# A change to a kernel

A Trainium2 kernel in Tile. Each change is traced through the code before it is run; then its result is given, and at the end why.

## The inputs

From the reference program:

~~~python
D_MODEL = 2048
BATCH = 1
SEQ = 512
DEPTH = 1
D_MIX = D_MODEL
D_SGU = D_MIX // 2
D_NA = D_MIX - D_SGU
SGU_CHUNK = 128
SGU_GROUP = 128
SGU_GROUPS = D_SGU // SGU_GROUP
NA_HEAD_DIM = 64
NA_HEADS = D_NA // NA_HEAD_DIM
GRID_W = 64
NA_KH_MAX = 8
NA_KW = 16
NA_QC = 16
NA_KC = NA_QC + NA_KW
IN_SPLITS = (D_SGU, 2 * D_SGU, 3 * D_SGU, 3 * D_SGU + D_NA, 3 * D_SGU + 2 * D_NA, 3 * D_SGU + 3 * D_NA)
D_IN = 3 * D_SGU + 4 * D_NA
DEEPNORM_ALPHA = (2 * DEPTH) ** 0.25
DEEPNORM_BETA = (8 * DEPTH) ** -0.25
ADA_SCALE = 0.1
LN_EPS = 1e-5
kernel_name = "hybrid_sgu_natten_deepnorm_adaln"
_first_inputs = setup_inputs
_narrow_inputs = setup_inputs
_drawn_inputs = setup_inputs
def setup_inputs(seed: int = 0) -> dict:
    key = jax.random.key(seed)
    ks = jax.random.split(key, 14)
    f32 = jnp.float32
    n = lambda k, s: jax.random.normal(k, s, f32)
    return {
        "x": n(ks[0], (BATCH, SEQ, D_MODEL)),
        "c": n(ks[1], (BATCH, D_MODEL)),
        "w_ada": n(ks[2], (DEPTH, D_MODEL, 3 * D_MODEL)) * (D_MODEL ** -0.5) * ADA_SCALE,
        "b_ada": n(ks[3], (DEPTH, 3 * D_MODEL)) * 0.01,
        "w_in": n(ks[4], (DEPTH, D_MODEL, D_IN)) * (D_MODEL ** -0.5),
        "sgu_norm_g": 1.0 + 0.02 * n(ks[5], (DEPTH, D_SGU)),
        "sgu_norm_b": 0.02 * n(ks[6], (DEPTH, D_SGU)),
        "w_spatial": n(ks[7], (DEPTH, SGU_GROUPS, SGU_CHUNK, SGU_CHUNK)) * (SGU_CHUNK ** -0.5),
        "b_spatial": 1.0 + 0.02 * n(ks[8], (DEPTH, SGU_GROUPS, SGU_CHUNK)),
        "rpb": 0.1 * n(ks[9], (DEPTH, NA_HEADS, 2 * NA_KH_MAX - 1, 2 * NA_KW - 1)),
        "w_out": n(ks[10], (DEPTH, D_MIX, D_MODEL)) * (D_MIX ** -0.5) * DEEPNORM_BETA,
        "ln_g": 1.0 + 0.02 * n(ks[11], (DEPTH, D_MODEL)),
        "ln_b": 0.02 * n(ks[12], (DEPTH, D_MODEL)),
    }
def setup_inputs(seed=0):
    import zlib
    import numpy as np
    out = dict(_first_inputs(seed))
    spreads = {}
    factors = {'b_ada': 8.0,
     'sgu_norm_g': 8.0,
     'sgu_norm_b': 8.0,
     'b_spatial': 8.0,
     'rpb': 8.0,
     'ln_g': 2.905,
     'ln_b': 2.906}
    for name, (base, spread) in spreads.items():
        noise = np.random.default_rng([zlib.crc32(name.encode()), seed]).standard_normal(out[name].shape)
        drawn = base * np.exp(spread * noise) if base else spread * noise
        out[name] = __import__('jax').numpy.asarray(drawn.astype(out[name].dtype))
    for name, factor in factors.items():
        out[name] = (out[name] * factor).astype(out[name].dtype)
    return out
def setup_inputs(seed=0):
    out = dict(_narrow_inputs(seed))
    wider = {'sgu_norm_g': 5.23,
     'sgu_norm_b': 5.03,
     'b_spatial': 5.85,
     'rpb': 4.42,
     'ln_g': 3.27,
     'ln_b': 3.27}
    for name, times in wider.items():
        mean = out[name].mean()
        out[name] = (mean + times * (out[name] - mean)).astype(out[name].dtype)
    return out
def setup_inputs(seed=0):
    import zlib
    import numpy as np
    out = dict(_drawn_inputs(seed))
    spreads = {}
    factors = {}
    for name, (base, spread) in spreads.items():
        noise = np.random.default_rng([zlib.crc32(name.encode()), seed]).standard_normal(out[name].shape)
        drawn = base * np.exp(spread * noise) if base else spread * noise
        out[name] = __import__('jax').numpy.asarray(drawn.astype(out[name].dtype))
    for name, factor in factors.items():
        out[name] = (out[name] * factor).astype(out[name].dtype)
    return out
~~~

## The kernel

This version passes the check below.

~~~python
from contextlib import ExitStack
from itertools import chain
import concourse.bass as bass
import concourse.tile as tile
from concourse import mybir
from concourse.masks import make_identity
from concourse._compat import with_exitstack
F32 = mybir.dt.float32
F32R = mybir.dt.float32r
AF = mybir.ActivationFunctionType
ALU = mybir.AluOpType
AX = mybir.AxisListType
PSUM = bass.MemoryType.PSUM
P = 128
D = 2048
T = 512
NK = D // P
NT = T // P
ALPHA = 2.0 ** 0.25
EPS = 1e-5
DH = 64
RPB_LEN = 512
COL_U, COL_V, COL_ZA = 0, 1024, 2048
COL_Q, COL_K, COL_VB, COL_ZB = 3072, 4096, 5120, 6144
RAW = 4
RAWG = 2
ADA = 7
SETS = 3
V, U, ZA, VZ0, KQ0 = range(5)
SEGMENTS = [([0], [VZ0, V, U, ZA, KQ0]), ([1], [VZ0, V, U, ZA, KQ0]), ([2], [VZ0, V, U, ZA, KQ0]), ([3], [VZ0, V, U, ZA, KQ0]),
            ([4, 5], [VZ0, V, U, ZA, KQ0]), ([6, 7], [KQ0, U, V, VZ0, ZA])]
BEFORE_LAST = 5 * 6
FIRST_GATE = 56
AHEAD, PER_PAIR = 16, 16
LASTS = [1, 1, 0, 0, 0, 0, 1, 1]
PACE_FIRST = (1.7, 24)
PACES = [(1.05, 1), (1.2, 3.15), (1.2, 3.3), (1.2, 3.15)]
PACE_GATE = (1.6, 2)
PIECES = [768, 512, 512, 256]
QUERIES = [(0, 192), (64, 320), (192, 448), (320, 512)]
SLOTS = [0, 192, 448, 704, 896]
def run(main, side, pace=1, start=0, finish=True):
    for i, _ in enumerate(main):
        if i >= start:
            for _ in range(int((i - start + 1) / pace) - int((i - start) / pace)):
                next(side, None)
    for _ in side if finish else ():
        pass
@with_exitstack
def hybrid_kernel(ctx: ExitStack, tc: tile.TileContext, x, c, w_ada, b_ada_cols, b_gate, w_in,
                  sgu_g, sgu_b, w_sp, b_sp, rpb, band_mask, w_out, ln_g, ln_b, out):
    nc = tc.nc
    pin = tc.keep_in_program_order
    const = ctx.enter_context(tc.tile_pool(name="const", bufs=1))
    wst = ctx.enter_context(tc.tile_pool(name="wst", bufs=3))
    ps_m = ctx.enter_context(tc.tile_pool(name="ps_m", bufs=4, space=PSUM))
    ps_x = ExitStack()
    ps_a = ps_x.enter_context(tc.tile_pool(name="ps_a", bufs=1, space=PSUM))
    rings = {"x": [ps_x.enter_context(tc.tile_pool(name="ps_x", bufs=2, space=PSUM))], "m": [ps_m]}
    turn = [0]
    def bank(ring="x"):
        turn[0] += ring == "m"
        pool = rings[ring][turn[0] % 5 == 0 if len(rings[ring]) > 1 else 0]
        return pool.tile([P, T], F32, name="ps" + ring, tag=ring)
    x_v = x.rearrange("(n p) d -> n p d", p=P)
    out_v = out.rearrange("(n p) d -> n p d", p=P)
    w_in_v = w_in.rearrange("(k p) n -> p k n", p=P)
    w_out_v = w_out.rearrange("(k p) n -> p k n", p=P)
    w_ada_v = w_ada.rearrange("(k p) n -> p k n", p=P)
    c_sb = const.tile([P, NK], F32, name="c_sb")
    nc.sync.dma_start(out=c_sb, in_=c)
    bada = const.tile([P, 2, NK], F32, name="bada")
    nc.scalar.dma_start(out=bada, in_=b_ada_cols.rearrange("p (s k) -> p s k", s=2))
    nc.vector.tensor_scalar(out=bada[:, 1, :], in0=bada[:, 1, :], scalar1=1.0, scalar2=None, op0=ALU.add)
    ones = const.tile([P, P], F32R, name="ones")
    nc.vector.memset(ones.bitcast(F32), 1.0)
    one = ones.bitcast(F32)[:, 0:1]
    gb = const.tile([P, 2, 8], F32, name="gb")
    nc.scalar.dma_start(out=gb[:, 0, :], in_=sgu_g)
    nc.scalar.dma_start(out=gb[:, 1, :], in_=sgu_b)
    mask = const.tile([P, 160], F32, name="mask")
    nc.scalar.dma_start(out=mask, in_=band_mask)
    nc.scalar.activation(out=c_sb, in_=c_sb, func=AF.Silu)
    ident = const.tile([P, P], F32, name="ident")
    make_identity(nc, ident)
    mhalf = const.tile([P, 16], F32, name="mhalf")
    nc.vector.memset(mhalf, -0.5)
    h_hi = const.tile([P, NK, T], F32R, name="h_hi")
    h_lo = const.tile([P, NK, T], F32R, name="h_lo")
    gate1 = const.tile([P, D], F32, name="gate1")
    def tok(t):
        return slice(t * P, (t + 1) * P)
    def rsqrt_var(var, n, rstd):
        t = wst.tile([P, n], F32, name="vareps", tag="vareps", bufs=2)
        nc.vector.tensor_scalar(out=t, in0=var, scalar1=EPS, scalar2=None, op0=ALU.add)
        nc.gpsimd.tensor_tensor(out=rstd, in0=t, in1=mhalf[:, :n], op=ALU.pow)
    plan = []
    loaded = []
    ready = []
    at = [0, 0]
    ada_before, ada_tiles, ada_load = [], [], [None]
    hold = [None]
    depth = [SETS]
    def plan_group(src, pieces, ks, lo):
        for k0 in ks:
            plan.append((src, k0, pieces, lo))
    def gate_part(step):
        return step // 2, slice((step % 2) * 1024, (step % 2 + 1) * 1024)
    def pump():
        while True:
            gate = at[0] < len(plan) and isinstance(plan[at[0]], int)
            room = (RAWG if gate else RAW - 1) - sum(g == gate for g, _ in loaded)
            w_room = at[0] < len(plan) and room > 0
            a_room = bool(ada_before) and len(ada_tiles) < ADA
            if a_room and (ada_before[0] <= at[0] or not w_room):
                ada_load[0](ada_tiles)
                ada_before.pop(0)
            elif w_room and (not ada_before or ada_before[0] > at[0]):
                load_w()
            else:
                return
    def load_w():
        what = plan[at[0]]
        at[0] += 1
        if isinstance(what, int):
            j, cs = gate_part(what)
            raw = hold[0].tile([P, 1024], F32, name="rawg", tag="rawg", bufs=RAWG)
            nc.sync.dma_start(out=raw, in_=w_ada_v[:, j, 2 * D + cs.start:2 * D + cs.stop])
        else:
            src, k0, pieces, _ = what
            raw = wst.tile([P, 1024], F32, name="raw", tag="raw", bufs=RAW)
            o = 0
            for c0, w in pieces:
                nc.sync.dma_start(out=raw[:, o:o + 2 * w].rearrange("p (k w) -> p k w", k=2), in_=src[:, k0:k0 + 2, c0:c0 + w])
                o += 2 * w
        loaded.append((isinstance(what, int), raw))
    def split_w():
        pump()
        if not loaded:
            load_w()
        what = plan[at[1]]
        at[1] += 1
        raw = loaded.pop(0)[1]
        if isinstance(what, int):
            j, cs = gate_part(what)
            pin(nc.vector.scalar_tensor_tensor(out=gate1[:, cs], in0=raw, scalar=c_sb[:, j:j + 1], in1=gate1[:, cs],
                                               op0=ALU.mult, op1=ALU.add))
            return
        src, k0, pieces, lo = what
        shape = [P, 1024]
        if src is w_out_v and pieces[0][0] >= T:
            c0, w = pieces[0]
            half = raw.rearrange("p (k w) -> p k w", k=2)
            nc.vector.tensor_tensor(out=half, in0=half, in1=gate1[:, c0:c0 + w].rearrange("p (o w) -> p o w", o=1).to_broadcast([P, 2, w]), op=ALU.mult)
        if len(plan) - 6 < at[1] <= len(plan) - 2:
            hi = hold[0].tile(shape, F32R, name="khi", tag="khi", bufs=4)
            low = hold[0].tile(shape, F32R, name="klo", tag="klo", bufs=4)
        else:
            if at[1] <= BEFORE_LAST and at[1] % (SETS + 1) == 0:
                hi, low = [hold[0].tile(shape, F32R, name=n, tag="extra", bufs=2) for n in ("xhi", "xlo")]
            else:
                hi = wst.tile(shape, F32R, name="whi", tag="whi", bufs=SETS)
                low = wst.tile(shape, F32R, name="wlo", tag="wlo", bufs=SETS)
        nc.scalar.copy(out=hi, in_=raw)
        eng = nc.gpsimd if lo == "pool" else nc.vector
        eng.tensor_tensor(out=low, in0=raw, in1=hi.bitcast(F32), op=ALU.subtract)
        ready.append((hi, low, k0, [w for _, w in pieces]))
    def split_halves():
        chunks = []
        for n in range(4):
            if n < 2:
                pump()
                _, k0, pieces, _ = plan[at[1]]
                at[1] += 1
                raw = loaded.pop(0)[1]
                hi, low = [wst.tile([P, 1024], F32R, name=name, tag=name, bufs=SETS) for name in ("whi", "wlo")]
                chunks.append((raw, hi, low, k0, [w for _, w in pieces]))
            raw, hi, low, k0, widths = chunks[n % 2]
            raw_k, hi_k, low_k = [t.rearrange("p (c k w) -> p k c w", k=2, w=widths[0])[:, n // 2] for t in (raw, hi, low)]
            pin(nc.scalar.copy(out=hi_k, in_=raw_k))
            pin(nc.gpsimd.tensor_tensor(out=low_k, in0=raw_k, in1=hi_k.bitcast(F32), op=ALU.subtract))
            if n >= 2:
                ready.append((hi, low, k0, widths))
            yield
    def next_ws(n):
        while at[1] < len(plan) and len(ready) < depth[0] + (at[1] < BEFORE_LAST):
            split_w()
        return [ready.pop(0) for _ in range(n)]
    def next_w():
        return next_ws(1)[0]
    def mm3(ps, wl, i, kl, chan_major, first, last, part=slice(0, T), of=lambda i: slice(i, T, 4)):
        hi, lo, k0, widths = wl
        kk = k0 + kl
        col, o = i * P if chan_major else part.start, 0
        for w in widths:
            if col < w:
                break
            col, o = col - w, o + 2 * w
        cs = slice(o + kl * w + col, o + kl * w + (col + P if chan_major else part.stop))
        if chan_major:
            trip = ((hi[:, cs], h_hi[:, kk, :]), (hi[:, cs], h_lo[:, kk, :]), (lo[:, cs], h_hi[:, kk, :]))
        else:
            t_hi, t_lo = h_hi[:, kk, of(i)], h_lo[:, kk, of(i)]
            trip = ((t_hi, hi[:, cs]), (t_hi, lo[:, cs]), (t_lo, hi[:, cs]))
        for j, (a, b) in enumerate(trip):
            nc.tensor.matmul(ps, lhsT=a, rhs=b, start=first and j == 0, stop=last and j == 2)
    def mm_vz(ps, wl, i, kl, first, last):
        if i >= 2:
            mm3(ps, wl, i, kl, True, first, last)
            return
        hi, lo, k0, (w, _) = wl
        cs = slice(kl * w, (kl + 1) * w)
        for t in range(2):
            a_hi, a_lo = [h[:, k0 + kl, tok(2 * i + t)] for h in (h_hi, h_lo)]
            for j, (a, b) in enumerate(((a_hi, hi), (a_hi, lo), (a_lo, hi))):
                nc.tensor.matmul(ps[:, t * w:(t + 1) * w], lhsT=a, rhs=b[:, cs], start=first and t == 0 and j == 0,
                                 stop=last and t == 1 and j == 2)
    def project(kind, evac):
        pss = [bank("m") for _ in range(4)]
        for ch in range(8):
            wl = next_w()
            for i in range(4):
                for kl in range(2):
                    ends = ch + kl == 0, ch == 7 and kl == 1
                    if kind == "vz":
                        mm_vz(pss[i], wl, i, kl, *ends)
                    else:
                        mm3(pss[i], wl, i, kl, kind == "c", *ends)
                if ch == 7:
                    evac(i, pss[i])
                yield
    KQS = [[(COL_K + q * 256, 256), (COL_Q + q * 256, 256)] for q in range(4)]
    VZS = [[(COL_VB + q * 256, 256), (COL_ZB + q * 256, 256)] for q in range(4)]
    EVEN = list(range(0, NK, 2))
    firsts = {V: [(COL_V, 512)], U: [(COL_U, 512)], ZA: [(COL_ZA, 512)], VZ0: VZS[0], KQ0: KQS[0]}
    for pairs, order in SEGMENTS:
        for q in order:
            plan_group(w_in_v, firsts[q], [2 * pair for pair in pairs], "pool")
    for q in range(1, 4):
        for pieces in (VZS[q], KQS[q]):
            for k in EVEN:
                plan_group(w_in_v, pieces, [k], "pool" if k == 12 else "dve")
    for col in (COL_V, COL_U, COL_ZA):
        plan_group(w_in_v, [(col + 512, 512)], EVEN, "dve")
    for step in range(32):
        plan.insert(FIRST_GATE + (step // 2) * 5 + 3 * (step % 2), step)
    for cg in range(4):
        plan_group(w_out_v, [(cg * 512, 512)], [8, 10, 12, 14, 0, 2, 4, 6], "dve")
    ya = ctx.enter_context(tc.tile_pool(name="ya", bufs=1))
    y_a0 = ya.tile([P, 4, T], F32, name="y_a0")
    y_a0 = [y_a0[:, i, :] for i in range(4)]
    res = []
    def vz_products(wl, last, evac=None):
        for i in range(4):
            for kl in range(2):
                mm_vz(res[i], wl, i, kl, False, last and kl == 1)
            if last:
                evac(i, res[i])
            yield
    mid = ExitStack()
    spool = mid.enter_context(tc.tile_pool(name="spool", bufs=1))
    def room(i, dtype=F32):
        return spool.tile([P, 1024], dtype, name="s", tag=f"s{i}")
    def four(*rooms):
        return [t[:, i * T:(i + 1) * T] for t in map(room, rooms) for i in range(2)]
    acc_v = four(0, 1)
    acc_z = four(2, 3)
    yb = mid.enter_context(tc.tile_pool(name="yb", bufs=1))
    y_b = [[t[:, i, :] for i in range(4)] for t in [yb.tile([P, 4, T], F32, name=f"y_b{i}") for i in range(2)]]
    accs = {V: (acc_v, False), U: (y_a0, True), ZA: (acc_z, True), KQ0: (y_b[1], True)}
    scratch = [gate1[:, i * T:(i + 1) * T] for i in range(4)]
    with tc.tile_pool(name="ph1", bufs=1) as ph1:
        hold[0] = ph1
        ada_groups = [(0, 1), (1, 1)] + [(k, 2) for k in EVEN[1:]]
        ada_plan = [(k0, nk, j0, 4 // nk) for k0, nk in ada_groups for j0 in range(0, NK, 4 // nk)]
        ada_at = [0]
        def load_ada(tiles):
            k0, nk, j0, step = ada_plan[ada_at[0]]
            ada_at[0] += 1
            w = nk * P
            wt = ph1.tile([P, step, 2, w], F32, name="wada", tag="ada", bufs=ADA)
            for s in range(2):
                nc.sync.dma_start(out=wt[:, :, s, :],
                                  in_=w_ada_v[:, j0:j0 + step, s * D + k0 * P:s * D + k0 * P + w])
            tiles.append(wt)
        ada_load[0] = load_ada
        for k0, nk in ada_groups:
            ada_before += [2 if k0 == 1 else 5 * k0 // 2 - 2 * (k0 > 2)] * (4 * nk)
        def ada_next():
            if not ada_tiles:
                pump()
            return ada_tiles.pop(0)
        modc = ph1.tile([P, 2, NK], F32, name="modc")
        zeros = h_lo[:, NK - 1, :P]
        nc.vector.memset(zeros.bitcast(F32), 0.0)
        xt = ph1.tile([P, NT, D], F32, name="xt")
        acc_ps = [ps_a.tile([P, T], F32, name=f"ada{i}") for i in range(2)]
        def ada_both(kk, rows):
            acc = acc_ps[0][:, :2 * P].rearrange("p (s w) -> p s w", s=2)
            even = scratch[0][:, :2 * P].rearrange("p (s w) -> p s w", s=2)
            pc = acc_ps[1][:, T - 2:]
            for j0 in range(0, NK, 4):
                wt = ada_next()
                for j in range(j0, j0 + 4):
                    cj = c_sb[:, j:j + 1]
                    if j % 4 in rows:
                        for s in range(2):
                            pin(nc.tensor.matmul(pc[:, s:s + 1], lhsT=wt[:, j - j0, s, :], rhs=cj, start=j == rows[0] and s == 0,
                                                 stop=False, skip_group_check=True))
                    elif j == 0:
                        nc.vector.tensor_scalar(out=acc, in0=wt[:, j - j0], scalar1=cj, scalar2=None, op0=ALU.mult)
                    else:
                        nc.vector.scalar_tensor_tensor(out=even if j == NK - 2 else acc, in0=wt[:, j - j0], scalar=cj, in1=acc,
                                                       op0=ALU.mult, op1=ALU.add)
                pump()
                yield
            for s in range(2):
                pin(nc.tensor.matmul(pc[:, s:s + 1], lhsT=even[:, s, :], rhs=one, start=False, stop=s == 1, skip_group_check=True))
            nc.vector.tensor_tensor(out=modc[:, :, kk:kk + 1], in0=pc.rearrange("p (s k) -> p s k", s=2), in1=bada[:, :, kk:kk + 1], op=ALU.add)
            yield
        def ada_vector(k0, nk, before=()):
            w, step = nk * P, 4 // nk
            even, both = [t[:, :2 * w].rearrange("p (s w) -> p s w", s=2) for t in scratch[:2]]
            accs = [t[:, :2 * w].rearrange("p (s w) -> p s w", s=2) for t in acc_ps]
            for j0 in range(0, NK, step):
                wt = ada_next()
                for j in range(j0, j0 + step):
                    cj, acc = c_sb[:, j:j + 1], accs[j % 2]
                    if j < 2:
                        nc.vector.tensor_scalar(out=acc, in0=wt[:, j - j0], scalar1=cj, scalar2=None, op0=ALU.mult)
                    else:
                        nc.vector.scalar_tensor_tensor(out=even if j == NK - 2 else acc, in0=wt[:, j - j0], scalar=cj, in1=acc,
                                                       op0=ALU.mult, op1=ALU.add)
                pump()
                yield
                if j0 == 2 * (k0 > 4):
                    yield from before
            nc.vector.tensor_tensor(out=both, in0=accs[1], in1=even, op=ALU.add)
        def ada_end(k0, nk):
            pc = acc_ps[0][:, T - 2:] if nk == 1 else bank()[:, :4]
            pc = pc.rearrange("p (s k) -> p s k", s=2)
            for s in range(2):
                for i in range(nk):
                    nc.tensor.matmul(pc[:, s, i:i + 1], lhsT=scratch[1][:, (nk * s + i) * P:(nk * s + i + 1) * P], rhs=one, start=True, stop=True)
            nc.vector.tensor_tensor(out=modc[:, :, k0:k0 + nk], in0=pc, in1=bada[:, :, k0:k0 + nk], op=ALU.add)
            yield
            for kk in range(k0, k0 + nk):
                make_h(kk, nk == 1)
                yield
        def make_h(kk, direct=False):
            xn = xt[:, :, kk * P:(kk + 1) * P]
            h_hi_k, h_lo_k = [h[:, kk, :].rearrange("p (n k) -> p n k", n=NT) for h in (h_hi, h_lo)]
            sc, bi = modc[:, 1, kk:kk + 1], modc[:, 0, kk:kk + 1]
            if direct:
                nc.scalar.activation(out=h_hi_k, in_=xn, func=AF.Identity, scale=sc, bias=bi)
                xn, x_k = scratch[2].rearrange("p (n k) -> p n k", n=NT), xn
                pin(nc.vector.tensor_scalar(out=xn, in0=x_k, scalar1=sc, scalar2=bi, op0=ALU.mult, op1=ALU.add))
            else:
                nc.scalar.activation(out=xn, in_=xn, func=AF.Identity, scale=sc, bias=bi)
                nc.scalar.copy(out=h_hi_k, in_=xn)
            nc.vector.tensor_tensor(out=h_lo_k, in0=xn, in1=h_hi_k.bitcast(F32), op=ALU.subtract)
        def prepare():
            for kk, rows in ((0, (1, 3)), (1, (3,))):
                yield from ada_both(kk, rows)
                make_h(kk, True)
                yield
            before = iter(())
            for k0 in EVEN[1:]:
                yield from ada_vector(k0, 2, before)
                yield
                before = ada_end(k0, 2)
            yield from before
        prep = prepare()
        def advance(n):
            for _ in range(n):
                next(prep, None)
        mv = ph1.tile([P, NT, 2], F32, name="mv")
        rstd = ph1.tile([P, NT], F32, name="rstd")
        for n in range(NT):
            for i in range(0, D, 1024):
                nc.sync.dma_start(out=xt[:, n, i:i + 1024], in_=x_v[n][:, i:i + 1024])
        def statistics(n):
            st = ph1.tile([P, 4, 6], F32, name="st", tag="st", bufs=2)
            for i in range(4):
                nc.vector.bn_stats(out=st[:, i, :], in_=xt[:, n, i * T:(i + 1) * T])
            nc.vector.bn_aggr(out=mv[:, n, :], in_=st)
            nc.vector.tensor_scalar(out=mv[:, n, 0:1], in0=mv[:, n, 0:1], scalar1=-1.0, scalar2=None, op0=ALU.mult)
            nc.vector.tensor_scalar(out=mv[:, n, 1:2], in0=mv[:, n, 1:2], scalar1=EPS, scalar2=None, op0=ALU.add)
        def inverse(n):
            nc.gpsimd.tensor_tensor(out=rstd[:, n:n + 1], in0=mv[:, n, 1:2], in1=mhalf[:, 0:1], op=ALU.pow)
        def normalise(n):
            xn = xt[:, n, :]
            for q in range(4):
                cs = slice(q * T, (q + 1) * T)
                eng = nc.vector if n >= 2 and q % 2 == 0 else nc.gpsimd
                pin(eng.tensor_scalar(out=xn[:, cs], in0=xn[:, cs], scalar1=mv[:, n, 0:1], scalar2=rstd[:, n:n + 1],
                                      op0=ALU.add, op1=ALU.mult))
                pt = bank("m").rearrange("p (i k) -> p i k", i=4)
                for i in range(4):
                    nc.tensor.transpose(pt[:, i, :], xn[:, q * T + i * P:q * T + (i + 1) * P], ident)
                nc.scalar.copy(out=xn[:, cs].rearrange("p (i k) -> p i k", i=4), in_=pt)
                yield
        for n in range(NT):
            statistics(n)
            if n:
                for _ in normalise(n - 1):
                    pass
            inverse(n)
        lasts = normalise(NT - 1)
        for what in LASTS:
            next(prep if what else lasts, None)
        halves = split_halves()
        for what in (0, 1, 0, 1, 0, 0):
            next(prep if what else halves)
        res += [bank("m") for _ in range(4)]
        turn[0] = 4
        def sum_evac(q, i, ps, seg):
            acc = accs[q][0][i]
            if seg == 0:
                nc.scalar.copy(out=acc, in_=ps)
            elif q == ZA and seg < 4:
                part = scratch[2 + i % 2]
                nc.scalar.copy(out=part, in_=ps)
                nc.gpsimd.tensor_tensor(out=acc, in0=part, in1=acc, op=ALU.add)
            else:
                nc.vector.tensor_tensor(out=acc, in0=ps, in1=acc, op=ALU.add)
        def sums(q, wls, i, seg):
            ps = bank()
            for n, wl in enumerate(wls):
                for kl in range(2):
                    mm3(ps, wl, i, kl, accs[q][1], n + kl == 0, n == len(wls) - 1 and kl == 1)
                if n < len(wls) - 1:
                    yield
            sum_evac(q, i, ps, seg)
            yield
        def first_segment():
            wz, wv = next_ws(2)
            for i in range(4):
                mm_vz(res[i], wz, i, 0, True, False)
            two = [bank() for _ in range(2)]
            for i in range(2):
                mm3(two[i], wv, i, 0, False, True, False)
            for steps, n in ((4, 3), (1, 5), (1, 0)):
                advance(steps)
                for _ in range(n):
                    pin(nc.tensor.matmul(res[0], lhsT=zeros, rhs=h_hi[:, 0, :], start=False, stop=False))
            for i in range(4):
                mm_vz(res[i], wz, i, 1, False, False)
            yield
            for i in range(2):
                mm3(two[i], wv, i, 1, False, False, True)
                sum_evac(V, i, two[i], 0)
                yield
            for i in range(2, 4):
                yield from sums(V, [wv], i, 0)
            for q in SEGMENTS[0][1][2:]:
                wls = next_ws(1)
                for i in range(4):
                    yield from sums(q, wls, i, 0)
        def segment(s):
            pairs, order = SEGMENTS[s]
            for q in order:
                if q == VZ0:
                    for _ in pairs:
                        yield from vz_products(next_w(), False)
                else:
                    wls = next_ws(len(pairs))
                    for i in range(4):
                        yield from sums(q, wls, i, s)
        steps, taken, total = 0, 0, 12 * (len(EVEN) - 1)
        for s in range(len(SEGMENTS) - 1):
            for _ in (segment(s) if s else first_segment()):
                steps += 1
                at_least = steps * 14 / AHEAD if steps <= AHEAD else 14 + (steps - AHEAD) * 12 / PER_PAIR
                while taken < min(total, int(at_least)):
                    advance(1)
                    taken += 1
        advance(total)
    ps_x.close()
    ps_x = ExitStack()
    rings["x"][0] = ps_x.enter_context(tc.tile_pool(name="ps_x1", bufs=4, space=PSUM))
    def sgu(half, v, y, wsT, bs, sv):
        hs = slice(half * 512, (half + 1) * 512)
        flat = wsT
        wsT, bs, sv = [t.rearrange("p (g q) -> p g q", g=4) for t in (wsT, bs, sv)]
        nc.scalar.dma_start(out=wsT, in_=w_sp[:, half * 4:(half + 1) * 4, :])
        nc.scalar.dma_start(out=bs, in_=b_sp[:, hs].rearrange("o (g p) -> o g p", g=4).to_broadcast([P, 4, P]))
        for n in range(4):
            mvs = wst.tile([P, 4, 2], F32, name="mvs", tag="mvs", bufs=2)
            rs = wst.tile([P, 4], F32, name="rss", tag="rss", bufs=2)
            st = wst.tile([P, 4, 6], F32, name="sts", tag="sts", bufs=2)
            for g in range(4):
                nc.vector.bn_stats(out=st[:, g, :], in_=v[n][:, tok(g)])
                nc.vector.bn_aggr(out=mvs[:, g, :], in_=st[:, g, :])
            rsqrt_var(mvs[:, :, 1], 4, rs)
            yield
            for g in range(4):
                nc.vector.tensor_scalar(out=v[n][:, tok(g)], in0=v[n][:, tok(g)], scalar1=mvs[:, g, 0:1],
                                        scalar2=rs[:, g:g + 1], op0=ALU.subtract, op1=ALU.mult)
            yield
        ps = bank()
        nc.tensor.matmul(ps, lhsT=ones.bitcast(F32), rhs=flat, start=True, stop=True)
        for g in range(4):
            nc.vector.scalar_tensor_tensor(out=bs[:, g, :], in0=ps[:, tok(g)], scalar=gb[:, 1, half * 4 + g:half * 4 + g + 1], in1=bs[:, g, :],
                                           op0=ALU.mult, op1=ALU.add)
        yield
        for g in range(4):
            ps = bank()
            for n in range(4):
                nc.tensor.matmul(ps[:, tok(n)], lhsT=v[n][:, tok(g)], rhs=wsT[:, g, :], start=True, stop=True)
            nc.vector.scalar_tensor_tensor(out=sv, in0=ps.rearrange("p (n q) -> p n q", n=4), scalar=gb[:, 0, half * 4 + g:half * 4 + g + 1],
                                           in1=bs[:, g:g + 1, :].to_broadcast([P, 4, P]), op0=ALU.mult, op1=ALU.add)
            yg = y[g].rearrange("p (q n) -> p n q", n=4)
            nc.vector.tensor_tensor(out=yg, in0=sv, in1=yg, op=ALU.mult)
            yield
    att_ctx = ExitStack()
    att = att_ctx.enter_context(tc.tile_pool(name="att", bufs=2))
    hold[0] = att
    def evac_kq(kq):
        k2, klo, q2 = kq
        half = [slice(0, 64), slice(64, 128)]
        def f(i, ps):
            pr = i % 2
            for hd in range(2):
                own, other = half[hd], half[1 - hd]
                if i < 2:
                    t = k2[:, 2 * pr + hd, :]
                    nc.scalar.copy(out=t[own], in_=ps[own])
                    nc.scalar.copy(out=t[other], in_=ps[own])
                    nc.vector.tensor_tensor(out=klo[own, 2 * pr + hd, :], in0=ps[own], in1=t[own].bitcast(F32), op=ALU.subtract)
                else:
                    t = q2[:, 2 * pr + hd, :]
                    nc.scalar.copy(out=t[own], in_=ps[own])
                    nc.vector.tensor_tensor(out=t[other], in0=ps[own], in1=t[own].bitcast(F32), op=ALU.subtract)
        return f
    def y_slot(qi, pr):
        return y_b[qi // 2][(qi % 2) * 2 + pr]
    def evac_vz(qi, vb):
        def f(i, ps):
            if i >= 2:
                nc.scalar.activation(out=y_slot(qi, i - 2), in_=ps, func=AF.Silu)
            else:
                nc.scalar.copy(out=vb[:, 2 * i:2 * i + 2, :], in_=ps.rearrange("p (t c) -> p t c", t=2))
        return f
    v_hi = att.tile([P, 4, 4, P], F32R, name="v_hi", bufs=1)
    v_lo = att.tile([P, 4, 4, 64], F32R, name="v_lo", bufs=1)
    nc.vector.memset(v_hi[:, :, :, 64:].bitcast(F32), 1.0)
    klo = att.tile([P, 4, T], F32R, name="klo", bufs=1)
    for hd in range(2):
        nc.gpsimd.memset(klo[64 - 64 * hd:128 - 64 * hd, hd::2, :].bitcast(F32), 0.0)
    def attention(qi, kq, vb):
        k2, klo, q2 = kq
        def scores(pr, hd, s, top):
            h = 2 * pr + hd
            tt = att.tile([P, 256], F32, name="tt", tag="tt")
            nc.scalar.dma_start(out=tt, in_=rpb[qi * 4 + h])
            bm = att.tile([P, 640], F32, name="bm", tag="bm", bufs=2)
            for o, j0, n in ((0, 64, 192), (192, 0, 256), (448, 0, 192)):
                bmv, ttv = [t.rearrange("p (j r) -> p j r", r=4) for t in (bm[:, o:o + n], tt[:, j0:j0 + n])]
                nc.gpsimd.tensor_tensor(out=bmv, in0=ttv, in1=mask[:, o // 4:(o + n) // 4].rearrange("p (j o) -> p j o", o=1)
                                        .to_broadcast([P, n // 4, 4]), op=ALU.add)
            yield
            for half in range(2):
                ps = bank()
                o = SLOTS[2 * half]
                for t in range(2 * half, 2 * half + 2):
                    po = ps[:, SLOTS[t] - o:SLOTS[t + 1] - o]
                    q, keys = slice(*QUERIES[t]), tok(t)
                    nc.tensor.matmul(po, lhsT=k2[:, h, keys], rhs=q2[:, h, q], start=True, stop=False)
                    nc.tensor.matmul(po, lhsT=klo[:, h, keys], rhs=q2[:, h, q], start=False, stop=True)
                nc.vector.scalar_tensor_tensor(out=s[:, o:o + 448], in0=ps[:, :448], scalar=DH ** -0.5,
                                               in1=bm[:, 192 * half:192 * half + 448], op0=ALU.mult, op1=ALU.add)
                yield
            twice = s[:, 64:832].rearrange("p (i b k) -> p i b k", i=3, b=2)
            nc.vector.tensor_tensor(out=top[:, 64:448].rearrange("p (i k) -> p i k", i=3), in0=twice[:, :, 0], in1=twice[:, :, 1], op=ALU.max)
            nc.gpsimd.tensor_copy(out=ends(top), in_=ends(s))
            yield
        def ends(a):
            n = a.shape[-1] // 64
            return a.rearrange("p (i k) -> p i k", k=64)[:, 0:n:n - 1]
        def maxima(top, out):
            nc.vector.transpose(out, top)
            r = att.tile([P, 32], F32, name="r", tag="rr", bufs=1)
            nc.vector.tensor_reduce(out=r, in_=out.rearrange("p (b k) -> p b k", k=32), axis=AX.X, op=ALU.max)
            yield
            g = att.tile([32, 4, 32], F32, name="g", tag="g", bufs=1)
            for q in range(4):
                nc.vector.tensor_copy(out=g[:, q], in_=r[32 * q:32 * q + 32])
            m = att.tile([P, 32], F32, name="m", tag="m", bufs=1)
            nc.vector.tensor_reduce(out=m[0:32], in_=g.rearrange("p q b -> p b q"), axis=AX.X, op=ALU.max)
            for q in range(1, 4):
                nc.vector.tensor_copy(out=m[32 * q:32 * q + 32], in_=m[0:32])
            nc.scalar.copy(out=top.rearrange("p (b k) -> p b k", k=32), in_=m.rearrange("p (b o) -> p b o", o=1).to_broadcast([P, 32, 32]))
            yield
            yield
            nc.vector.transpose(out, top)
            yield
        def shift(s, m):
            twice = s[:, 64:832].rearrange("p (i b k) -> p i b k", i=3, b=2)
            mid = m[:, 64:448].rearrange("p (i o k) -> p i o k", i=3, o=1).to_broadcast([P, 3, 2, P])
            nc.gpsimd.tensor_tensor(out=twice, in0=twice, in1=mid, op=ALU.subtract)
            nc.gpsimd.tensor_tensor(out=ends(s), in0=ends(s), in1=ends(m), op=ALU.subtract)
        def values(pr, hd, hi, lo, sums):
            h = 2 * pr + hd
            ps = bank()
            for t in range(4):
                q, sl = slice(*QUERIES[t]), slice(SLOTS[t], SLOTS[t + 1])
                nc.tensor.matmul(ps[:, q], lhsT=v_hi[:, t, h, :], rhs=hi[:, sl], start=t == 0, stop=False, skip_group_check=True)
                nc.tensor.matmul(ps[0:64, q], lhsT=v_lo[:, t, h, :], rhs=hi[:, sl], start=False, stop=False, skip_group_check=True)
                nc.tensor.matmul(ps[:, q], lhsT=v_hi[:, t, h, :], rhs=lo[:, sl], start=False, stop=t == 3, skip_group_check=True)
            nc.vector.transpose(sums, ps[64:128])
            return ps
        vv = vb.rearrange("p t (h c) -> p t h c", h=4)
        nc.scalar.copy(out=v_hi[:, :, :, 0:64], in_=vv)
        nc.vector.tensor_tensor(out=v_lo, in0=vv, in1=v_hi[:, :, :, 0:64].bitcast(F32), op=ALU.subtract)
        for pr in range(2):
            last = qi == 3 and pr == 1
            sc = [room(0), att.tile([P, 1024], F32, name="s", tag="vb", bufs=1) if last else room(1)]
            sc = [t[:, :SLOTS[4]] for t in sc]
            x = att.tile([P, 2, 2 * T], F32, name="x", tag="hi", bufs=1)
            for hd in range(2):
                yield from scores(pr, hd, sc[hd], x[:, 0, hd * T:(hd + 1) * T])
            yield from maxima(x[:, 0], x[:, 1])
            for hd in range(2):
                shift(sc[hd], x[:, 1, hd * T:(hd + 1) * T])
                yield
            prob = []
            hi = att.tile([P, 2, 2 * T], F32R, name="hi", tag="hi", bufs=1)
            for hd, sh in enumerate(sc):
                hih, loh = hi[:, hd, :SLOTS[4]], room((2, 0 if last else 3)[hd], F32R)[:, :SLOTS[4]]
                prob.append((hih, loh))
                nc.scalar.activation(out=sh, in_=sh, func=AF.Exp)
                yield
                nc.scalar.copy(out=hih, in_=sh)
                yield
                nc.gpsimd.tensor_tensor(out=loh, in0=sh, in1=hih.bitcast(F32), op=ALU.subtract)
                yield
            yield
            yield
            w = att.tile([P, T], F32, name="w", tag="w", bufs=1)
            pss = []
            for hd in range(2):
                pss.append(values(pr, hd, *prob[hd], w[64 * hd:64 * hd + 64]))
                yield
            rec = att.tile([P, 16, 1], F32, name="rec", tag="r", bufs=1)
            nc.vector.reciprocal(out=rec, in_=w.rearrange("p (b k) -> p b k", k=32)[:, :, 0:1])
            wide = att.tile([P, T], F32, name="wide", tag="hi", bufs=1)
            nc.scalar.copy(out=wide.rearrange("p (b k) -> p b k", k=32), in_=rec.to_broadcast([P, 16, 32]))
            yield
            nc.vector.transpose(w, wide)
            for hd in range(2):
                wh = w[64 * hd:64 * hd + 64]
                nc.vector.tensor_tensor(out=wh, in0=pss[hd][0:64], in1=wh, op=ALU.mult)
            yield
            nc.gpsimd.tensor_tensor(out=y_slot(qi, pr), in0=w, in1=y_slot(qi, pr), op=ALU.mult)
            yield
    def kq_tile():
        return (att.tile([P, 4, T], F32R, name="k2", tag="k2", bufs=1), klo,
                att.tile([P, 4, T], F32R, name="q2", tag="q2", bufs=1))
    def vb_tile():
        return att.tile([P, 4, 256], F32, name="vb", tag="vb", bufs=1)
    vb, kq = vb_tile(), kq_tile()
    def last_segment():
        pairs, order = SEGMENTS[-1]
        for q in order:
            pss = None if q == VZ0 else [bank() for _ in range(4)]
            for n, pair in enumerate(pairs):
                wl, last = next_w(), n == len(pairs) - 1
                if q == VZ0:
                    yield from vz_products(wl, last, evac_vz(0, vb))
                    continue
                for i in range(4):
                    for kl in range(2):
                        mm3(pss[i], wl, i, kl, accs[q][1], n + kl == 0, last and kl == 1)
                    if last:
                        acc = accs[q][0][i]
                        nc.vector.tensor_tensor(out=acc, in0=pss[i], in1=acc, op=ALU.add)
                        if q == KQ0:
                            evac_kq(kq)(i, acc)
                        elif q == ZA:
                            nc.scalar.activation(out=acc, in_=acc, func=AF.Silu)
                            nc.vector.tensor_tensor(out=y_a0[i], in0=y_a0[i], in1=acc, op=ALU.mult)
                        else:
                            nc.scalar.activation(out=acc, in_=acc, func=AF.Gelu)
                    yield
    def gating():
        yield from sgu(0, acc_v, y_a0, *scratch[:2], y_b[0][3])
        nc.gpsimd.memset(gate1, 0.0)
        nc.scalar.dma_start(out=gate1[0:1, :], in_=b_gate)
    first_gating = gating()
    run(last_segment(), first_gating, *PACE_FIRST, finish=False)
    ps_x.close()
    rings["x"][0] = ctx.enter_context(tc.tile_pool(name="ps_x2", bufs=3, space=PSUM))
    rings["m"].append(ctx.enter_context(tc.tile_pool(name="ps_m5", bufs=1, space=PSUM)))
    for qi in range(1, 4):
        side = attention(qi - 1, kq, vb)
        if qi == 1:
            side = chain(first_gating, side)
        vb = vb_tile()
        def both():
            yield from project("vz", evac_vz(qi, vb))
            yield from project("c", evac_kq(next_kq))
        next_kq = kq = kq_tile()
        run(both(), side, *PACES[qi - 1])
    def gate_sum(pool):
        for i in range(4):
            part = gate1[:, i * T:(i + 1) * T]
            hi, lo = [pool.tile([P, T], F32R, name=f"g{n}", tag=f"g{n}", bufs=2) for n in ("hi", "lo")]
            nc.scalar.copy(out=hi, in_=part)
            nc.vector.tensor_tensor(out=lo, in0=part, in1=hi.bitcast(F32), op=ALU.subtract)
            yield
            pg = bank()
            nc.tensor.matmul(pg, lhsT=ones, rhs=hi, start=True, stop=False)
            nc.tensor.matmul(pg, lhsT=ones, rhs=lo, start=False, stop=True)
            nc.vector.tensor_scalar(out=part, in0=pg, scalar1=1.0, scalar2=None, op0=ALU.add)
            yield
    last_att = attention(3, kq, vb)
    v1, y_a1 = [], []
    def gelu_to(tiles, rooms):
        def f(i, ps):
            if i % 2 == 0:
                tiles.extend(four(rooms[i // 2]))
            nc.scalar.activation(out=tiles[i], in_=ps, func=AF.Gelu)
        return f
    def last_two():
        yield from project("t", gelu_to(v1, (1, 3)))
        yield from project("c", gelu_to(y_a1, (0, 2)))
    run(last_two(), last_att, *PACES[3])
    att_ctx.close()
    with tc.tile_pool(name="sg1", bufs=1) as sg:
        gtiles = [sg.tile([P, 512], F32, name=f"sgp{i}") for i in range(3)]
        def gate_and_sgu():
            yield from sgu(1, v1, y_a1, *gtiles)
            yield from gate_sum(sg)
        def evac_za(i, ps):
            zt = sg.tile([P, T], F32, name="zt", tag="zt", bufs=2)
            nc.scalar.activation(out=zt, in_=ps, func=AF.Silu)
            nc.vector.tensor_tensor(out=y_a1[i], in0=y_a1[i], in1=zt, op=ALU.mult)
        run(project("c", evac_za), gate_and_sgu(), *PACE_GATE)
        for i, y in enumerate(y_b[0] + y_b[1] + y_a0 + y_a1):
            hi, lo = h_hi[:, i, :], h_lo[:, i, :]
            nc.scalar.copy(out=hi, in_=y)
            nc.vector.tensor_tensor(out=lo, in0=y, in1=hi.bitcast(F32), op=ALU.subtract)
    mid.close()
    with tc.tile_pool(name="ph3", bufs=1) as ph3:
        xr = ph3.tile([P, NT, D], F32, name="xr")
        for n in range(NT):
            nc.scalar.dma_start(out=xr[:, n, :], in_=x_v[n])
        gl = ph3.tile([P, D], F32, name="gl")
        bl = ph3.tile([P, D], F32, name="bl")
        nc.scalar.dma_start(out=gl, in_=ln_g.to_broadcast([P, D]))
        nc.scalar.dma_start(out=bl, in_=ln_b.to_broadcast([P, D]))
        st = ph3.tile([P, NT, 5, 6], F32, name="st3")
        mv = ph3.tile([P, NT, 2], F32, name="mv3")
        rs = ph3.tile([P, NT], F32, name="rs3")
        hold[0] = ph3
        def evac_o(t, c0, ps, n):
            cs = slice(c0, c0 + ps.shape[-1])
            tmp = ps
            if c0 < T:
                tmp = ph3.tile([P, T], F32, name="tmpo", tag="tmpo", bufs=2)[:, :ps.shape[-1]]
                nc.vector.tensor_tensor(out=tmp, in0=ps, in1=gate1[:, cs], op=ALU.mult)
            nc.vector.scalar_tensor_tensor(out=xr[:, t, cs], in0=xr[:, t, cs], scalar=ALPHA, in1=tmp, op0=ALU.mult, op1=ALU.add)
            nc.vector.bn_stats(out=st[:, t, n, :], in_=xr[:, t, cs])
        def finish(t):
            nc.vector.bn_aggr(out=mv[:, t, :], in_=st[:, t, :5 if t == NT - 1 else 4])
            rsqrt_var(mv[:, t, 1:2], 1, rs[:, t:t + 1])
            for o in range(0, D, 1024):
                cs = slice(o, o + 1024)
                nc.vector.scalar_tensor_tensor(out=xr[:, t, cs], in0=xr[:, t, cs], scalar=mv[:, t, 0:1], in1=gl[:, cs],
                                               op0=ALU.subtract, op1=ALU.mult)
            o = 0
            for n, w in enumerate(PIECES if t == NT - 1 else [1024, 1024]):
                cs = slice(o, o + w)
                nc.vector.scalar_tensor_tensor(out=xr[:, t, cs], in0=xr[:, t, cs], scalar=rs[:, t:t + 1], in1=bl[:, cs],
                                               op0=ALU.mult, op1=ALU.add)
                (nc.scalar if n % 2 else nc.sync).dma_start(out=out_v[t][:, cs], in_=xr[:, t, cs])
                o += w
        def out_w(ch):
            wl = next_w()
            return wl[:2] + (2 * ch,) + wl[3:]
        WHOLE, HALVES = [slice(0, T)], [slice(0, T // 2), slice(T // 2, T)]
        for cg in range(4):
            last = cg == 3
            parts = [HALVES if last and t == NT - 1 else WHOLE for t in range(NT)]
            pss = [[bank("m")[:, :p.stop - p.start] for p in parts[t]] for t in range(NT)]
            def products(t, i, wl, ch):
                for kl in range(2):
                    mm3(pss[t][i], wl, t, kl, False, ch + kl == 0, ch == 7 and kl == 1, parts[t][i], tok)
            def evac(t, i):
                evac_o(t, cg * T + parts[t][i].start, pss[t][i], cg + i)
            early = 2 if last else 8
            for ch in range(early):
                wl = out_w(ch)
                for t in range(NT):
                    for i in range(len(parts[t])):
                        products(t, i, wl, ch)
                    if ch == 7:
                        evac(t, 0)
            if last:
                depth[0] = 5
                kept = [None] * 8
                for t in range(NT):
                    for i in range(len(parts[t])):
                        for ch in range(early, 8):
                            if kept[ch] is None:
                                kept[ch] = out_w(ch)
                            products(t, i, kept[ch], ch)
                        evac(t, i)
                    finish(t)
_INS = ["x", "c", "w_ada", "b_ada_cols", "b_gate", "w_in", "sgu_g", "sgu_b", "w_sp", "b_sp", "rpb", "band_mask", "w_out", "ln_g", "ln_b"]
def _band_mask(np):
    m = np.full((8, 16, 80), -1e30, np.float32)
    for c in range(16):
        for o, first, n, edge in ((0, 0, 24, range(8)), (24, -8, 32, ()), (56, -8, 24, range(8, 16))):
            for i in range(n):
                q = first + i
                if q in edge or -8 <= c - q <= 7:
                    m[:, c, o + i] = 0.0
    return np.broadcast_to(_keys(m).reshape(128, 10, 1, 8), (128, 10, 2, 8)).reshape(128, 160)
def _keys(a):
    rest = a.shape[2:]
    return a.reshape(4, 2, 2, 8, -1).transpose(2, 1, 3, 0, 4).reshape(128, *rest)
def _layout(inputs):
    import numpy as np
    a = {k: np.asarray(v) for k, v in inputs.items()}
    b_ada = a["b_ada"].reshape(3, 2048)
    rp = np.zeros((16, RPB_LEN), np.float32)
    rp[:, 16:16 + 480].reshape(16, 15, 32)[:, :, :31] = a["rpb"].reshape(16, 15, 31)
    rp = rp[:, ::-1]
    win = np.stack([rp[:, 248 - 32 * r - c:504 - 32 * r - c] for r in range(8) for c in range(16)])
    win = _keys(win.reshape(8, 16, 16 * 256)).reshape(128, 16, 4, 2, 4, 8)
    win = win.transpose(1, 0, 4, 3, 5, 2)
    w_sp = a["w_spatial"].reshape(8, 2, 8, 8, 2, 8, 8).transpose(5, 4, 6, 0, 2, 1, 3)
    return {
        "x": a["x"].reshape(4, 2, 8, 8, 2048).transpose(2, 1, 3, 0, 4).reshape(512, 2048),
        "c": a["c"].reshape(16, 128).T,
        "w_ada": a["w_ada"].reshape(2048, 6144),
        "b_ada_cols": b_ada[:2].reshape(32, 128).T,
        "b_gate": b_ada[2:3],
        "w_in": a["w_in"].reshape(2048, 7168),
        "sgu_g": a["sgu_norm_g"].reshape(8, 128).T,
        "sgu_b": a["sgu_norm_b"].reshape(8, 128).T,
        "w_sp": w_sp.reshape(128, 8, 128),
        "b_sp": a["b_spatial"].reshape(8, 2, 8, 8).transpose(0, 2, 1, 3).reshape(1, 1024),
        "rpb": win.reshape(16, 128, 256),
        "band_mask": _band_mask(np),
        "w_out": a["w_out"].reshape(2048, 2048),
        "ln_g": a["ln_g"].reshape(1, 2048),
        "ln_b": a["ln_b"].reshape(1, 2048),
    }
def kernel(**inputs):
    import numpy as _np
    import concourse.bacc as _bacc
    from concourse.bass_utils import run_bass_kernel_spmd as _run
    nc = _bacc.Bacc("TRN2", target_bir_lowering=False, num_devices=1, dynamic_dma_scratch_size=1024)
    laid = _layout(inputs)
    arrays, args = {}, []
    for name in _INS:
        a = _np.ascontiguousarray(laid[name])
        arrays[f"in_{name}_dram"] = a
        args.append(nc.dram_tensor(f"in_{name}_dram", a.shape, mybir.dt.from_np(a.dtype), kind="ExternalInput").ap())
    args.append(nc.dram_tensor("out_0_dram", (512, 2048), F32, kind="ExternalOutput").ap())
    with tile.TileContext(nc) as tc:
        hybrid_kernel(tc, *args)
    r = _run(nc, [arrays], core_ids=[0])
    out = r.results[0]["out_0_dram"].reshape(8, 2, 8, 4, 2048).transpose(3, 1, 0, 2, 4)
    return _np.ascontiguousarray(out).reshape(1, 512, 2048)
~~~

## The check

Each version is built for the chip and then run in the instruction-level simulator with its race detector on. The run must end, and the outputs must be finite and agree with the reference within bounds. A version can fail by a data race, a semaphore race, a deadlock, NaN or inf, wrong values, a read of memory that it has not written, or a refusal by the build. The simulator fills memory that was never written with NaN and refuses most reads of bytes that still belong to an earlier tile. Tile gives a tile its slot at its first write; tiles of one tag take their slots in the order in which the code first writes them, while other ready work may be reordered; a deadlock over slots is found when the kernel is built.

## Change 1, to the kernel above

~~~diff
--- before.py
+++ after.py
@@ -28,7 +28,7 @@
 SETS = 3
 V, U, ZA, VZ0, KQ0 = range(5)
 SEGMENTS = [([0], [VZ0, V, U, ZA, KQ0]), ([1], [VZ0, V, U, ZA, KQ0]), ([2], [VZ0, V, U, ZA, KQ0]), ([3], [VZ0, V, U, ZA, KQ0]),
-            ([4, 5], [VZ0, V, U, ZA, KQ0]), ([6, 7], [KQ0, U, V, VZ0, ZA])]
+            ([4, 5], [V, U, ZA, KQ0, VZ0]), ([6, 7], [KQ0, U, V, VZ0, ZA])]
 BEFORE_LAST = 5 * 6
 FIRST_GATE = 56
 AHEAD, PER_PAIR = 16, 16
@@ -60,7 +60,7 @@
     turn = [0]
     def bank(ring="x"):
         turn[0] += ring == "m"
-        pool = rings[ring][turn[0] % 5 == 0 if len(rings[ring]) > 1 else 0]
+        pool = rings[ring][turn[0] % 5 == 3 if len(rings[ring]) > 1 else 0]
         return pool.tile([P, T], F32, name="ps" + ring, tag=ring)
     x_v = x.rearrange("(n p) d -> n p d", p=P)
     out_v = out.rearrange("(n p) d -> n p d", p=P)
~~~

### Trace

1. The diff in order.
 - Hunk 1: `SEGMENTS[4]`, pairs [4, 5], changes its order from [VZ0, V, U, ZA, KQ0] to [V, U, ZA, KQ0, VZ0]. It touches the weight plan, the tags "whi"/"wlo"/"extra", the `res` banks and the "x" PSUM ring.
 - Hunk 2: `bank` picks the fifth pool `ps_m5` when `turn[0] % 5 == 3` instead of 0. It touches PSUM tag "m" in `ps_m` (4 slots) and `ps_m5` (1 slot), and also "x" calls if that ring has two pools.

2. Plan against consumption for segment 4. `plan_group` runs over the same `order`, with ks [8, 10] per quantity. `segment(4)` takes `next_ws(2)` for V, U, ZA, KQ0, then `next_w()` twice for VZ0. Plan entries 21 to 30 are V8, V10, U8, U10, ZA8, ZA10, KQ8, KQ10, VZ8, VZ10, matching consumption. The last segment is planned after it, so `BEFORE_LAST` = 30 still holds.

3. Does the "extra" tag or the depth of `ready` run out? Extra is used when `at[1] <= 30 and at[1] % 4 == 0`: entries 4 to 28. Ready holds at most 3+1 = 4 sets. Any four consecutive sets include one extra and three whi. Previously VZ0 took singles 21, 22, then pairs 23-24 and so on; now pairs are 21-22 up to 27-28, then singles 29, 30. Before this segment, segments 0 to 3 consume 20 sets. `next_ws(2)` fills ready to 4, entries 21 to 24, then pops 21 and 22. The next call fills 25 and 26 while 23 and 24 remain. whi writes: 21, 22, 23, 25, 26, 27, 29, 30. Set 25 takes the slot of 21, whose products have been emitted by then, since `sums` finished four i. The old order had the same pair form with offset: pop 23-24 and write 25-26. Writes follow releases in both, so no slot cycle.

4. The h chunks: are h columns 8 to 11 made before V reads them? The steps before segment 4 matter. First_segment yields: 1 + 2 + 2 (V i=2,3, one each) + 12 = 17. Segments 1 to 3: VZ0 gives 4, four others give 4 each, so 20 each: 60. Total 77 steps. At step 77 `at_least` = 14 + 61*12/16 = 59.75, so 59 advances by then, on top of the nine in LASTS and halves plus six in first_segment. The first V yield in segment 4 comes after `mm3` of wl 0 (k 8, 9), which needs `make_h(8)` and `make_h(9)` emitted earlier; the second half (k 10, 11) comes at the following step.

5. Count prep yields. `ada_both`: 4 + 1, then one after make_h, so 6 each, 12 for kk 0 and 1. For k0 = 2: `ada_vector` nk=2, step 2, 8 yields plus one = 9; its `before` empty. For k0 = 4: 8 + 3 from ada_end(2) + 1 = 12. Each later k0 is 12. ada_end(k0) finishes within k0+2's vector: cumulative after k0=2: 21; k0=4: 33; 6: 45; 8: 57; 10: 69; 12: 81.
 ada_end(8) is run in k0=10, after j0 == 2 (second yield): items at 57+2, then yields 60, 61, 62. make_h(8) comes before yield 61, make_h(9) before 62. ada_end(10) lies at 72 to 74: make_h(10) before 73, make_h(11) before 74.

6. Advances available. LASTS has four ones; halves list has two ones: 6. First_segment: 4+1+1 = 6, total 12. So 12 + taken. At step 77: 12 + 59 = 71 calls, k 8 and 9 exist (62). k 10, 11 need 74 calls, so taken 62, i.e. 14 + (s-16)*0.75 >= 62, s = 80. 

7. Old order: VZ0 pair 8 yields steps 78 to 81, then VZ0 with k 10 first read while producing step 82, after 81 steps: met (62.75). New order: V i=0 does wl 0, yields (step 78), then reads k 10 after taken = int(60.5) = 60, calls 72. Call 72 is ada_end(10)'s first yield; make_h(10) is not emitted until 73, make_h(11) until 74.8. Does anything else write h at k 10 earlier? h_hi and h_lo are written by `make_h` and much later by the y loop; `zeros` covers only `h_lo[:, 15, :P]`. Tile orders a read after writes already traced, so a write traced later becomes a write after the read. So the V matmul with `lhsT=h_hi[:, 10, slice(0,T,4)]` reads bytes nobody has written. As a check on the count: 12 + total 84 = 96, and prep has 12 + 9 + 72 + 3 = 96 yields. The counts agree.

9. Hunk 2. `turn[0] = 4` is set after the res banks. The first project takes turns 5 to 8: old gave 5 to `ps_m5`; new gives 8. Then 13, 18 and so on. Each run of five turns still has four `ps_m` slots and one `ps_m5`. At turns 5 to 7 the ps_m slots were freed by `evac_vz(0, vb)`. At most four are live per group, each evacuated in i order, so tile waits resolve it. "x" has one pool and index 0. In the last w_out group five banks are live: any five consecutive turns contain one residue 3, so four in ps_m and one in ps_m5 fit. Closed.

10. Forecast: hunk 2 only shifts rotation. Hunk 1 makes the V product for k 10 be emitted two advances too early, fixed in program order on every schedule. The operand is never-written SBUF, which the simulator holds as NaN; the earliest fault is the read itself, with NaN as its consequence.

Verdict before the run: it reads memory that it has not written, or goes out of bounds (chance of passing: 4 in 100).

### Result

The version read memory that it had not written, or went out of bounds.

~~~text
RuntimeError: Attempt to read data for sbuf tensor h_hi_90 (id: 13) accessed memory that's uninitialized
~~~

## Trying a fix

Step 7 of the trace found this fault. The uninitialized tensor `h_hi_90` is likely `h_hi`, read at k 10 by the first V product of segment 4. The repair must supply advance 62 by step 78; raising `at_least` there keeps the new order.

~~~diff
--- before.py
+++ after.py
@@ -472,5 +472,5 @@
             for _ in (segment(s) if s else first_segment()):
                 steps += 1
-                at_least = steps * 14 / AHEAD if steps <= AHEAD else 14 + (steps - AHEAD) * 12 / PER_PAIR
+                at_least = steps * 14 / AHEAD if steps <= AHEAD else 14 + (steps - AHEAD) * 12 / PER_PAIR + 2 * (s == 4)
                 while taken < min(total, int(at_least)):
                     advance(1)
~~~

At step 78 `at_least` becomes 62.5, so 62 advances plus the 12 earlier calls reach call 74, which emits `make_h(11)` before step 79 reads k 10 and 11. Three advances now fall in one step, with one "x" bank open for V and one used by `ada_end(10)`, which fits two slots. The cap of 84 stays. Weight slots reuse only consumed sets, so a hidden second fault seems unlikely. Chance of passing: 91 in 100.

The patched version passed the check.

The run confirms that 62 advances by step 78 are enough. It does not test a smaller raise, or the patched version on a chip. The patch cures the fault by moving the writes ahead of the reads, with no call of `prep` to spare. It gives up a little of segment 4's even pacing, since until the cap of 84 two more advances have been made at each of its steps than without the patch. By the same count, `advance(2)` before that segment's loop would also serve (not run).

## Why change 1 failed

The deciding rule is from the code and the stated check: a write must be traced before its reader, for a later one is ordered after the read. In the original order nothing but the pacing protected these columns: VZ0's first four steps in segment 4 let the advances catch up.

By the code a chip would be harmed: matmuls would take whatever SBUF held, and nothing would repeat them once the column was made (not run).

The trace in hindsight. The trace's forecast was right, and step 7 decided it with 72 calls made against 73 needed.

False: step 4, "the nine in LASTS and halves"; it is six (four plus two), as step 6 uses. Step 7, "make_h(11) until 74.8"; it is call 74. Step 10, "two advances too early" for k 10; it is one, and two only for k 11. Step 3, of the old order, "pop 23-24 and write 25-26": sets 25 and 26 were split before 23 and 24 were popped, and the next call split 27 and 28; the finding of no slot cycle stands.

The changed `turn[0] % 5 == 3` was cleared in step 9, and the patched version keeps it and passes.

To carry over. When consumers are reordered under a paced generator that emits their producer, count the generator's calls before the first read of each new column; work moved away may have supplied the needed steps.
